# A change to a kernel

A Trainium2 kernel in raw Bass. Each change is traced through the code before it is run; then its result is given, and at the end why.

## The inputs

From the reference program:

~~~python
D_MODEL = 1024
BATCH = 1
SEQ = 128
DEPTH = 1
DEC_BATCH = 1
DEC_SEQ = 512
PAST_LEN = 128
GRID_W = 64
EPS = 1e-6
FOURIER_GROUPS = 8
FOURIER_GROUP_DIM = 128
FOURIER_DIM = FOURIER_GROUPS * FOURIER_GROUP_DIM
D_INNER = 2 * D_MODEL
HEAD_DIM = 64
N_HEADS = D_INNER // HEAD_DIM
N_GROUPS = 4
HEADS_PER_GROUP = N_HEADS // N_GROUPS
D_STATE = 128
GN = N_GROUPS * D_STATE
CONV_DIM = D_INNER + 2 * GN
CONV_W = 5
CHUNK = 128
COL_Z = FOURIER_DIM
COL_XBC = COL_Z + D_INNER
COL_DT = COL_XBC + CONV_DIM
COL_GATE = COL_DT + 2 * N_HEADS
D_IN_PROJ = COL_GATE + 2 * D_MODEL
PEER_HEADS = 8
N_KEYS = 128
N_EXPERTS = N_KEYS * N_KEYS
D_KEY = 256
HALF_KEY = D_KEY // 2
TOPK = 16
TOKEN_BLOCK = 128
kernel_name = 'hybrid_fnet_ssd_peer_diffusion_step'
_drawn_inputs = setup_inputs
def setup_inputs(seed: int = 0) -> dict:
    key = jax.random.key(seed)
    ks = jax.random.split(key, 32)
    f32 = jnp.float32
    nrm = lambda k, shape, s: jax.random.normal(k, shape, f32) * s
    dt0 = jnp.exp(jax.random.uniform(ks[14], (DEPTH, 2, N_HEADS), f32, np.log(1e-3), np.log(1e-1)))
    return {
        'x_prompt': nrm(ks[0], (BATCH, SEQ, D_MODEL), 1.0),
        'x_sample': nrm(ks[1], (DEC_BATCH, DEC_SEQ, D_MODEL), 1.0),
        'state_ssd': nrm(ks[2], (DEC_BATCH, DEPTH, 2, N_HEADS, HEAD_DIM, D_STATE), 0.1),
        'c': nrm(ks[3], (DEC_BATCH, D_MODEL), 1.0),
        'c_ctx': nrm(ks[4], (D_MODEL,), 1.0),
        'w_ada': nrm(ks[5], (DEPTH, D_MODEL, 6 * D_MODEL), 0.3 * D_MODEL ** -0.5),
        'b_ada': nrm(ks[6], (DEPTH, 6 * D_MODEL), 0.02),
        'norm_mix_pre': 1.0 + nrm(ks[7], (DEPTH, D_MODEL), 0.02),
        'norm_mix_post': 1.0 + nrm(ks[8], (DEPTH, D_MODEL), 0.02),
        'norm_ffn_pre': 1.0 + nrm(ks[9], (DEPTH, D_MODEL), 0.02),
        'norm_ffn_post': 1.0 + nrm(ks[10], (DEPTH, D_MODEL), 0.02),
        'w_in': nrm(ks[11], (DEPTH, D_MODEL, D_IN_PROJ), D_MODEL ** -0.5),
        'w_conv': nrm(ks[12], (DEPTH, CONV_W, CONV_DIM), CONV_W ** -0.5),
        'b_conv': nrm(ks[13], (DEPTH, CONV_DIM), 0.02),
        'a_log': jnp.log(jax.random.uniform(ks[15], (DEPTH, 2, N_HEADS), f32, 1.0, 16.0)),
        'dt_bias': dt0 + jnp.log(-jnp.expm1(-dt0)),
        'd_skip': 1.0 + nrm(ks[16], (DEPTH, 2, N_HEADS), 0.1),
        'ssd_norm': 1.0 + nrm(ks[17], (DEPTH, D_INNER), 0.02),
        'w_fourier': nrm(ks[18], (DEPTH, FOURIER_DIM, D_MODEL), FOURIER_DIM ** -0.5),
        'w_ssd_out': nrm(ks[19], (DEPTH, D_INNER, D_MODEL), D_INNER ** -0.5),
        'w_out': nrm(ks[20], (DEPTH, D_MODEL, D_MODEL), D_MODEL ** -0.5),
        'peer_query': nrm(ks[21], (DEPTH, D_MODEL, PEER_HEADS * D_KEY), D_MODEL ** -0.5),
        'peer_sub_keys': nrm(ks[22], (DEPTH, PEER_HEADS, 2, N_KEYS, HALF_KEY), HALF_KEY ** -0.5),
        'peer_u': nrm(ks[23], (DEPTH, N_EXPERTS, D_MODEL), D_MODEL ** -0.5),
        'peer_v': nrm(ks[24], (DEPTH, N_EXPERTS, D_MODEL), D_MODEL ** -0.5),
    }
def setup_inputs(seed=0):
    import zlib
    import numpy as np
    out = dict(_drawn_inputs(seed))
    spreads = {}
    factors = {'state_ssd': 3.555,
     'norm_mix_post': 4.766,
     'norm_ffn_post': 8.0,
     'd_skip': 2.868,
     'ssd_norm': 4.597}
    for name, (base, spread) in spreads.items():
        noise = np.random.default_rng([zlib.crc32(name.encode()), seed]).standard_normal(out[name].shape)
        drawn = base * np.exp(spread * noise) if base else spread * noise
        out[name] = __import__('jax').numpy.asarray(drawn.astype(out[name].dtype))
    for name, factor in factors.items():
        out[name] = (out[name] * factor).astype(out[name].dtype)
    return out
~~~

## The kernel

This version passes the check below. Parts that the changes do not touch are left out, as marked.

~~~python
from contextlib import ExitStack, contextmanager
import numpy as np
import concourse.bass as bass
from concourse import mybir
from concourse.bass import ds
# ... lines 6 to 11 stand in the diff
AX = mybir.AxisListType
P = 128
D = 1024
KT = D // P
NT = 5
LAT = (NT - 1) * P
TOK = NT * P
HEADS, HD, NG = 32, 64, 4
HG = HEADS // NG
# ... lines 21 to 28 left out
PH, TOPK, NKEY = 8, 16, 128
EPS = 1e-6
GELU_C, GELU_A = float(np.sqrt(2 / np.pi)), 0.044715
NEG = -1e30
LOWEST = -3.0e38
NS = NT * PH
# ... lines 35 to 37 left out
STAGES = ("GB0", "SO0", "SO1", "GB1", "SO2", "SO3", "WO0", "WO1")
# ... lines 39 to 75 left out
def out_product(t, j):
    return Q["l", "WO0"] + 2 * WO_ORDER.index(t) + j
def query_unit(half, pair):
    return half + 4 * pair if half < 4 else 2 * half + pair
def unit_user(n):
    half, pair = (n % 4, n // 4) if n < 8 else divmod(n, 2)
    return 2 * (half // 2) + pair
T_NORM1, T_XB, T_YC, T_MC, T_HC, T_YL, T_ML, T_HL = 0, 10, 38, 42, 44, 46, 62, 70
XB_UNITS = 7
EVEN = LAT // 2 + 1
LEAD = 20
# ... lines 87 to 93 stand in the diff
    places = [(name, i) for name in WITH if name[:2] != "WO" for i in range(4)]
    for name, i in places + [(name, i) for i in range(4) for name in ("WO0", "WO1")]:
        at[name, i] = []
        while done >= TOPK * (s + 1):
            at[name, i].append(s)
            s += 1
        done += WITH[name][i]
    return at, s, done
GATES, GATES_DONE, STEPS_DONE = gates_before()
PICKS = PH * TOPK
APART, WHOLE = (1, 2), (3, 4)
GATHERED = 3 * PICKS
APART_LEAD = 40
V_ROWS, U_ROWS, LATE_ROWS = (0, 1, 2, 3), (4, 5, 6, 7), (6, 7, 8, 9)
def row_slot(kind, k):
    j = k - PICKS
# ... lines 110 to 115 left out
ROW_ORDER = ([row for j in range(PICKS + LEAD) for row in [("u", j)] * (j < PICKS) + [("v", j - LEAD)] * (j >= LEAD)]
             + [row for j in range(2 * PICKS + APART_LEAD)
                for row in [("u", PICKS + j)] * (j < 2 * PICKS) + [("v", PICKS + j - APART_LEAD)] * (j >= APART_LEAD)])
def turns(slots):
    seen, number, before = {}, [], []
    for k, slot in enumerate(slots):
        before.append(seen.get(slot, (0, None))[1])
        seen[slot] = (seen.get(slot, (0, None))[0] + 1, k)
        number.append(seen[slot][0])
    return number, before
# ... lines 126 to 136 stand in the diff
HOTS = 2
IN_TABLE = 16
FEATURES = 6
CODE_ROWS = FEATURES * IN_TABLE + 2
IN_BUILD = 44
APART_BUILD = [(u + 1) * IN_BUILD // UNITS - u * IN_BUILD // UNITS for u in range(UNITS)]
APART_BETWEEN = 104
HALF = NKEY // 2
# ... lines 145 to 149 left out
          + [("v", HALF + i) for i in SECOND_ORDER])
B_SLOT = ([n % NSLOT for n in range(HALF)] + [n % NSLOT for n in range(2 * HALF)] + [n % NSLOT for n in range(HALF)])
B_TURN, B_BEFORE = turns(B_SLOT)
B_NUMBER = {blk: n for n, blk in enumerate(BLOCKS)}
U_ORDER = FIRST_ORDER + [HALF + i for i in SECOND_ORDER]
S_NUMBER = {i: n for n, i in enumerate(U_ORDER)}
def after_step(n):
    return 16 * n + 24
# ... lines 158 to 164 stand in the diff
    for n in range(2 * PH):
        step = after_step(n)
        if step + 8 < START_1:
            where = ("first", GATES_FIRST[n])
        elif step < START_BETWEEN:
            where = ("build", max(0, step - START_1) * UNITS // sum(APART_BUILD))
        elif step < START_LAST:
            where = ("between", (step - START_BETWEEN) * HALF // APART_BETWEEN)
        else:
            where = ("last",)
        at.setdefault(where, []).append(PH + n)
# ... lines 176 to 180 left out
def mults_at():
    at = {}
    for n in range(HALF):
        at.setdefault(START_BETWEEN + (MULT_LAG + n) * APART_BETWEEN // HALF, []).append(n)
# ... lines 185 to 188 left out
NORM_STEP = max(PICKS + APART_LEAD, START_LAST)
NORM_TOPS = PH + min((pair[0] for j, pair in APART_TOP_AT.items() if j > NORM_STEP), default=2 * PH)
# ... lines 191 to 226 left out
        start, before = self.n, self.marks
# ... lines 228 to 232 left out
def layer_kernel(nc, a, outs):
    y_out, st_out = outs
    with ExitStack() as ctx:
        def sb(name, shape, dt=F32):
            return ctx.enter_context(nc.sbuf_tensor(name, shape, dt))
# ... lines 238 to 240 left out
        shp = sb("shape_consts", [P, 7, P])
        sel = sb("sel_sb", [P, HEADS])
        ident, tri, ones = shp[:, 0, :], [shp[:, 1, :], shp[:, 2, :]], shp[:, 3, :]
        identb = sb("identb", [P, P], BF16)
        maskb = sb("maskb", [P, 2, P], BF16)
        eps = sb("eps", [P, 1])
        cond = sb("cond_sb", [P, KT, 2])
        adab = sb("adab_sb", [P, 48])
        mod = sb("mod", [P, 48, 2])
        norms = sb("norms_sb", [P, 4, KT])
        scl = sb("scl", [P, 4, KT, 2])
        ssdn = sb("ssdn_sb", [P, 16])
        convw = sb("convw_sb", [P, 24, TAPS])
        convb = sb("convb_sb", [P, 24])
        hrow = sb("hrow", [P, 3, 2 * HEADS])
        dsum = sb("dsum", [P, HEADS])
# ... lines 257 to 263 stand in the diff
        def at(kb, n):
            o = int(kb * KB)
            assert o + n <= 200 * KB, (kb, n)
            return arena[:, o:o + n]
        tab = at(189, 7 * NT * 64).rearrange("p (i t h) -> p i t h", i=7, t=NT)
        dt_, dA, ncs, ecs, ecd, dtd, tmp = (tab[:, i] for i in range(7))
        wdt = at(197.75, KT * 64).rearrange("p (k h) -> p k h", k=KT)
        hT = at(0, KT * TOK).rearrange("p (k t) -> p k t", k=KT)
        ring = [at(20 + 16 * s, 16 * KB) for s in range(2)]
# ... lines 273 to 343 left out
            return mix_c if t == 0 else mix_l[:, t - 1, :]
        def x1(t):
            return x1_c if t == 0 else x1_l[:, t - 1, :]
        def row(kind, t):
            return rows[kind][1 if t else 0]
        score_w = at(76, 2 * 16 * P).rearrange("p (t n) -> p t n", t=2)
        score_a = [at(kb, 2 * P) for kb in (*range(142, 150), *range(158, 162), 127.25, 128.25, 129.25, 130.25)]
        rowbuf = [at(kb, D) for kb in (166, 170, 174, 186, 92, 96, 190, 194, 110, 114)]
        pv_c, pv_a = at(135.25, D), [at(16, D), at(178, D)]
# ... lines 353 to 359 stand in the diff
        squares = at(135.25, 4 * PICKS)
        code_lhs = at(139.25, IN_TABLE * P // 2).bitcast(BF16).rearrange("p (n k) -> p n k", n=IN_TABLE)
        code_rhs = [at(kb, IN_TABLE * P // 2).bitcast(BF16).rearrange("p (g c) -> p g c", c=UNIT * P) for kb in (40, 143.25)]
        hot_i = [at(kb, UNIT * P).rearrange("p (t i) -> p t i", t=UNIT) for kb in (132.25, 134.25)]
        hot_j = [at(36 + 2 * i, UNIT * P) for i in range(HOTS)]
        staged = [at(20 + 8 * i, HALF * IN_GROUP).rearrange("p (i t) -> p i t", i=HALF) for i in range(2)]
        gates_in = [at(131.25 + 4 * i, GROUPS * CHUNK * IN_GROUP).rearrange("p (g i t) -> p g i t", g=GROUPS, i=CHUNK)
                    for i in range(2)]
        blocks = [at(20 + 4 * i, D) for i in range(NSLOT)]
        Aw = at(44, HALF * 2 * P).rearrange("p (i t) -> p i t", i=HALF)
        def entries(which, n, count=1):
            first = PICKS
            got = tables_c[which][:, n:n + count] if n < first else tables_a[which][:, n - first:n - first + count]
            return got.bitcast(I32) if which == 0 else got
        IDX, DTAB, WTAB = range(3)
        scratch = at(118, 6 * KB)
        sw2 = at(118, 256).rearrange("p (h n) -> p h n", h=2)
# ... lines 377 to 386 stand in the diff
        pstat = small[:, 10].rearrange("p (w i) -> p w i", w=8)
        esum_a, sums_w = small[:, 11, TOPK:], small[:, 8, TOPK:]
        iota = shp[:, 6, :]
        S = {}
        def s(name):
            if name not in S:
                S[name] = sem(name)
            return S[name]
        NAMES = ("consts_in cond_in cond_rows_in cond_rows_ready x_in pos_in w_free ada_free ada_dots ada_dots_2 cond_rows_2_in cond_rows_2_ready dtT_full dtT_out tr_act tm_full tm_free tr_full tr_free cond_ready ada_rows ada_done coef_ready "
# ... lines 396 to 400 left out
                 "keys_in keys_l_in fq_full fq_out fs_full fs_out sc_full sc_free topk_done topw_done ge_done w_done u_used "
# ... lines 402 to 417 left out
        CONSTS = ["shp", "sel", "ada_b", "norms", "ssd_norm", "conv_w", "conv_b", "a_log", "dt_bias", "d_skip"]
# ... lines 419 to 423 left out
        def _(sp):
# ... lines 425 to 433 left out
            for dst, name in ((shp, "shp"), (sel, "sel"), (adab, "ada_b"), (norms, "norms"), (ssdn, "ssd_norm"),
# ... lines 435 to 478 left out
            def slot_free(n):
# ... lines 480 to 487 left out
                elif who == "l" and name[:2] == "WO":
                    sp.wait_ge(s("tm_full"), q_end("l", "WO1") - (name == "WO0"))
# ... lines 490 to 509 left out
            for name in ("Z2", "Z3", "FO0", "FO1", "GA0", "GA1", "GB0", "SO0", "SO1", "GB1"):
# ... lines 511 to 515 left out
            for name in ("SO2", "SO3", "WO0", "WO1"):
# ... lines 517 to 519 left out
            for name in ("FO0", "FO1", "GA0", "GA1", "Z0", "Z1", "Z2", "Z3", "GB0", "SO0", "SO1", "GB1", "SO2", "SO3"):
                load_tail("l", name)
            sp.wait_ge(s("tm_full"), q_end("l", "GB1"))
            sp.dma_start(x1_l, a["x"][P:, :].rearrange("(t p) c -> p t c", p=P)).then_inc(s("x1_in"), 16)
            load_tail("l", "WO0")
            load_tail("l", "WO1")
# ... lines 526 to 529 left out
            sp.wait_ge(s("tm_full"), q_end("l", "WO1"))
# ... lines 531 to 544 left out
            def load_block(n):
# ... lines 546 to 549 left out
                src = a["peer_ut"][i] if kind == "u" else a["peer_v"][NKEY * i:NKEY * i + NKEY, :]
# ... lines 551 to 558 left out
            sp.wait_ge(s("topk_done"), PH + 6)
# ... lines 560 to 580 left out
        def _(pe):
# ... lines 582 to 681 left out
            def scan_group(g, overlap):
                def beside(i):
                    xbc_tile(g + 1, i) if overlap else fourier_tile(i)
                beside(0)
# ... lines 686 to 692 left out
                beside(1)
# ... lines 694 to 699 left out
                for k, (d, c) in enumerate(STATES):
                    if k == 3:
                        beside(2)
# ... lines 703 to 706 left out
                def decay_rows(u):
                    c, hq = divmod(u, 2)
                    for d in range(2):
# ... lines 710 to 713 left out
                        mm(b[:, :], identb[:], maskb[:, d, :].unsqueeze(1).broadcast_to([P, 4, P]),
                           start=True, stop=False, skip_group_check=True)
                        for j in range(4):
                            last = mm(b[:, j * P:(j + 1) * P],
                                      selg[0:96, 4 * hq + j:4 * hq + j + 1].broadcast_to([96, P]), csT[0:96, c, d, :],
# ... lines 719 to 724 left out
                for u in range(2 * NT):
# ... lines 726 to 730 left out
                    if not overlap and u in FOURIER_BESIDE:
                        beside(FOURIER_BESIDE[u])
# ... lines 733 to 771 left out
            def row_units(u, kinds, who):
                for kind in kinds:
                    for h in range(2):
                        if u >= 2:
                            pe.wait_ge(s("row_free"), u - 1)
                        for i in range(4):
# ... lines 778 to 780 left out
                            last = mm(bank[6 + h][:, i * P:(i + 1) * P], col.broadcast_to([P, P]), ident, start=True, stop=True)
# ... lines 782 to 827 left out
            job("c", "GB1", h_lhs)
            job("c", "SO2", y_lhs, 16, 256)
            job("c", "SO3", y_lhs, 16, 256)
            pe.wait_ge(s("coef_ready"), 5)
            row_units(0, (0, 1), 0)
            pe.wait_ge(s("gt_used"), g_end("c", "SO3"))
# ... lines 834 to 845 left out
            pe.wait_ge(s("tm_free"), q_end("c", "WO1"))
# ... lines 847 to 886 left out
            job("l", "GB1", h_lhs)
            job("l", "SO2", y_lhs, 16, 256)
            job("l", "SO3", y_lhs, 16, 256)
            row_units(8, (0, 1, 2, 3), 1)
            pe.wait_ge(s("row_free"), 16)
            for t in LAT4:
                pe.wait_ge(s("gt_used"), G["l", "SO3"] + t)
# ... lines 894 to 939 left out
            pe.wait_ge(s("tm_free"), q_end("l", "WO1"))
# ... lines 941 to 951 left out
            for half in range(4, 2 * PH):
# ... lines 953 to 956 left out
            scores(PH - 1)
# ... lines 958 to 987 left out
            def v_block(i):
# ... lines 989 to 993 left out
                for t in range(2):
                    for half in range(2):
                        last = mm(bank[2 * t + half][:, :], Aw[:, i % HALF, t * P:t * P + P], v[:, 512 * half:512 * half + 512],
                                  start=(i == 0), stop=(i == NKEY - 1), skip_group_check=True)
                last.then_inc(s("av_done"), 1)
            pe.wait_ge(s("fs_out"), 2 * PH)
# ... lines 1000 to 1019 left out
        def _(act):
# ... lines 1021 to 1146 left out
            def take_so(who, name):
                for i, t in enumerate(TILES[who]):
                    between(who, name, i)
# ... lines 1150 to 1152 left out
            def take_gb(who, name, before):
                for i, t in enumerate(TILES[who]):
                    between(who, name, i)
# ... lines 1156 to 1167 left out
            def gates(item):
                act.wait_ge(s("u_used"), (item + 1) * TOPK)
                if item >= PH:
                    e, g_ = entries(DTAB, item * TOPK, TOPK), entries(WTAB, item * TOPK, TOPK)
                    A(e, e, ACT.Exp, accum_out=esum_a[:, item - PH:item - PH + 1])
# ... lines 1173 to 1178 left out
            def between(who, name, i):
                if who == "l":
                    for item in GATES.get((name, i), []):
                        gates(item)
# ... lines 1183 to 1236 left out
            take_gb("c", "GB1", "SO1")
            take_so("c", "SO2")
            take_so("c", "SO3")
# ... lines 1240 to 1259 left out
            for i, t in enumerate(LAT4):
                between("l", "FO0", i)
                take(Q["l", "FO0"] + i, a_out(t, slice(0, 512)), ACT.Copy)
            for i, t in enumerate(LAT4):
                between("l", "FO1", i)
                take(Q["l", "FO1"] + i, a_out(t, slice(512, 1024)), ACT.Copy)
            for j in range(2):
                for i in range(4):
                    between("l", f"GA{j}", i)
                    gate("l", f"GA{j}", i, ACT.Sigmoid)
            for j in range(4):
                for i in range(4):
                    between("l", f"Z{j}", i)
# ... lines 1273 to 1277 left out
            for t in LAT4:
                square_y(t, 3)
            root(slice(31, 35), ROOT_Y["l"])
            act.wait_ge(s("topk_done"), PH)
            take_gb("l", "GB0", None)
            turned_l(3)
            act.wait_ge(s("rstdy"), 2)
            take_so("l", "SO0")
            take_so("l", "SO1")
# ... lines 1287 to 1292 stand in the diff
                take_turned(T_ML + u, mTl[:, 4 * h:4 * h + 4, t * P:(t + 1) * P])
            def take_h2(n):
                t = WO_ORDER[n]
                for h in range(2):
                    u = T_HL + 2 * n + h
                    act.wait_ge(s("tr_full"), u + 1)
                    A(h2Tp[t // 2 - (t % 2 == 0)][:, 4 * h:4 * h + 4, (t + 1) % 2 * P:((t + 1) % 2 + 1) * P],
                      bank[5 + u % 2][:, :].rearrange("p (k t) -> p k t", k=4), ACT.Copy).then_inc(s("tr_free"), 1)
            def norms_of(n):
                t = WO_ORDER[n]
# ... lines 1303 to 1308 stand in the diff
                between("l", "WO1", n)
                take_wo("l", "WO1", t, n)
                norms_of(n)
                if n >= 2:
                    take_h2(n - 2)
            def take_queries(half, pairs=(0, 1)):
                for pair in pairs:
                    n = query_unit(half, pair)
# ... lines 1317 to 1320 left out
            def take_scores(h):
# ... lines 1322 to 1325 left out
                for t in range(2):
                    last = A(score_a[PH * t + h], bank[4 + (2 * h + 1) % 4][:, 256 * t:256 * t + 256], ACT.Copy)
# ... lines 1328 to 1335 left out
            late = list(range(GATES_DONE, PH))
# ... lines 1337 to 1346 left out
            for half in range(4, 2 * PH):
# ... lines 1348 to 1350 left out
            take_scores(PH - 1)
            def take_s(n, i):
                act.wait_ge(s("s_full"), n + 1)
                if i >= HALF:
                    act.wait_ge(s("av_done"), i - HALF + 1)
                elif i == 32:
                    act.wait_ge(s("topw_done"), 2 * PH)
                elif i == 48:
                    act.wait_ge(s("u_used"), PICKS + 30)
# ... lines 1360 to 1366 stand in the diff
                    act.wait_ge(s("topw_done"), 2 * PH)
                    ij = ij_all.rearrange("p (w t) k -> p w t k", w=2)
                    by_index = features.rearrange("p t (w c) k -> p w t c k", w=2)
                    A(by_index[:, :, :, 0, :], ij, ACT.Copy)
                    A(d_w, d_w, ACT.Exp).then_inc(s("ew_done"), 1)
                    act.wait_ge(s("squares_done"), 1)
                    A(by_index[:, :, :, 1, :], squares.rearrange("p (w t k) -> p w t k", w=2, t=2), ACT.Copy).then_inc(s("high_done"), 1)
                for item in APART_GATES.get(("first", n), []):
                    gates(item)
# ... lines 1376 to 1404 left out
            for n, i in enumerate(SECOND_ORDER):
                take_s(HALF + n, HALF + i)
                for item in APART_GATES.get(("between", n), []):
                    gates(item)
            for n, item in enumerate(APART_GATES.get(("last",), [])):
                gates(item)
                if n == 0:
                    act.wait_ge(s("vc_used"), 2 * PICKS)
# ... lines 1413 to 1416 left out
            act.wait_ge(s("av_done"), NKEY)
            act.wait_ge(s("topk_done"), 3 * PH)
# ... lines 1419 to 1430 left out
            act.wait_ge(s("vc_used"), 3 * PICKS)
# ... lines 1432 to 1435 left out
        def _(pool):
            TT = nc.gpsimd.tensor_tensor
# ... lines 1438 to 1442 left out
            with pool.Fori(0, NG) as g:
# ... lines 1444 to 1446 left out
                for k, (d, c) in enumerate(STATES):
                    if k < 4:
                        wait_alone(pool, s("tr_free"), g * XB_UNITS + T_XB + TURN.index(c) + 1)
                    TT(xd[:, k, :].rearrange("p (r w) -> p r w", r=HG), x8[c],
                       dtd[:, c, ds(g * HG + 32 * d, HG)].unsqueeze(2).broadcast_to([P, HG, HD]),
                       ALU.mult).then_inc(s("xd_ready"), 1)
                def decay_dt(u):
# ... lines 1454 to 1456 left out
                    TT(eb, eb, dt_[:, c, ds(g * HG + 32 + 4 * hq, 4)].unsqueeze(2).broadcast_to([P, 4, P]),
                       ALU.mult).then_inc(s("eb_ready"), 1)
                def x_skip(c):
                    wait_alone(pool, s("y_free"), g * NT + c + 1)
                    TT(xD.rearrange("p (r w) -> p r w", r=HG), x8[c],
                       dsum[:, ds(g * HG, HG)].unsqueeze(2).broadcast_to([P, HG, HD]),
# ... lines 1463 to 1492 left out
            for j in range(CSTEPS):
                if j < PICKS:
# ... lines 1495 to 1502 left out
            def rows_of_apart(n):
                for _ in range(n):
# ... lines 1505 to 1507 left out
                    if j < 2 * PICKS:
                        if j % TOPK == 0:
                            pool.wait_ge(s("topk_done"), PH + j // TOPK + 1)
# ... lines 1511 to 1515 left out
                        u_row(PICKS + j)
                    if j >= APART_LEAD:
                        v_row(PICKS + j - APART_LEAD)
# ... lines 1519 to 1529 left out
            rows_of_apart(START_BETWEEN - START_1)
            for j in range(START_BETWEEN, ASTEPS):
                rows_of_apart(1)
                if j == START_BETWEEN + 12:
# ... lines 1534 to 1542 left out
        def _(dve):
            for nm in ("y_free",):
                dve.nop().then_inc(s(nm), 1)
            V = nc.vector
            TT, TS, STT, CP = V.tensor_tensor, V.tensor_scalar, V.scalar_tensor_tensor, V.tensor_copy
            ch = Chain(dve, s("dve"))
            def rstd(cols, n, std_sem, var_sem, turn=1):
                TS(cols, cols, 1.0 / n, EPS, ALU.mult, ALU.add).then_inc(s(var_sem), 1)
                dve.wait_ge(s(std_sem), turn)
# ... lines 1552 to 1560 stand in the diff
            CP(maskb[:], shp[:, 4:6, :]).then_inc(s("identb_ready"), 1)
            TT(dsum[:], hrow[:, 2, 0:HEADS], hrow[:, 2, HEADS:], ALU.add)
            dve.wait_ge(s("x_in"), 16)
            dve.wait_ge(s("pos_in"), 16)
            for t in range(1, NT):
                TT(x0[:, t, :], x0[:, t, :], pos0[:, t - 1, :], ALU.add).then_inc(s("x_ready"), 1)
            dve.wait_ge(s("ssq1"), NT)
            rstd(stat[:, 0:NT], D, "std1", "var1")
            ch(V.reciprocal(stat[:, 0:NT], stat[:, 0:NT]))
            dve.wait_ge(s("x_ready"), NT - 1)
            for t in range(NT):
                TS(x0[:, t, :], x0[:, t, :], stat[:, t:t + 1], None, ALU.mult).then_inc(s("xn_ready"), 1)
            def modulation(b, first, end):
                ch(TT(mod[:, first:end], bank[b][:, 0:2 * (end - first)].rearrange("p (m c) -> p m c", c=2),
                      adab[:, first:end].unsqueeze(2).broadcast_to([P, end - first, 2]), ALU.add))
            def one_plus(i, m, n):
                return STT(scl[:, i], mod[:, m * 8:m * 8 + 8, :], 1.0, norms[:, n, :].unsqueeze(2).broadcast_to([P, KT, 2]),
                           ALU.add, ALU.mult)
            blocks_left = iter(range(DOTS_TO - DOTS_FROM))
            def ada_dots(count):
                for i in [next(blocks_left) for _ in range(count)]:
# ... lines 1582 to 1584 left out
                    for c in range(2):
                        last = V.tensor_tensor_reduce(out=(dot_out[i % 2], dot_rows[i % DOT_SLOTS])[c], in0=dot_rows[i % DOT_SLOTS], in1=cond_rows[:, c, :], scale=1.0,
                                                      scalar=0.0, op0=ALU.mult, op1=ALU.add,
# ... lines 1588 to 1593 left out
            for t in range(NT):
                who, u = 1 if t else 0, T_NORM1 + 2 * t
                dve.wait_ge(s("tr_full"), u + 1)
                for k in range(4):
                    last = TS(hT[:, k, t * P:(t + 1) * P], bank[5][:, k * P:(k + 1) * P],
                              scl[:, 0, k, who:who + 1], mod[:, SH1 * 8 + k, who:who + 1], ALU.mult, ALU.add)
# ... lines 1600 to 1607 left out
            all5 = lambda r: r.unsqueeze(1).broadcast_to([P, NT, 64])
            ch(TT(v, b7, all5(hrow[:, 1, :]), ALU.add))
            STT(tmp, v, -1.0, v, ALU.mult, ALU.min).then_inc(s("v_ready"), 1)
            TS(dt_, v, 0.0, None, ALU.max)
            ch(TS(hrow[:, 0, :], hrow[:, 0, :], -1.0, None, ALU.mult))
            dve.wait_ge(s("softp"), 1)
            ch(TT(dt_, dt_, tmp, ALU.add))
            TT(dA, dt_, all5(hrow[:, 0, :]), ALU.mult).then_inc(s("dA_ready"), 1)
            dve.wait_ge(s("cs_full"), 1)
            ch(TS(ncs, b7, -1.0, None, ALU.mult))
            TT(tmp, b0, ncs, ALU.add).then_inc(s("tmc_ready"), 1)
            parts = csb.rearrange("p t d k h -> p (t d) k h")
            left = dtd.rearrange("p t (d h) -> p (t d) h", d=2)
            ch(CP(parts[:, :, 0, :], ncs.rearrange("p t (d h) -> p (t d) h", d=2)))
            ch(TT(left, ncs.rearrange("p t (d h) -> p (t d) h", d=2), parts[:, :, 0, :], ALU.subtract))
            ch(CP(parts[:, :, 1, :], left))
            ch(TT(left, left, parts[:, :, 1, :], ALU.subtract))
            ch(CP(parts[:, :, 2, :], left))
            V.memset(selg[:], 0.0).then_inc(s("csb_ready"), 1)
            dve.wait_ge(s("exps_ready"), 3)
            TT(dtd, dt_, tmp, ALU.mult).then_inc(s("tabs_ready"), 1)
            for lo, hi in ((0, 2), (130, 134), (646, 648)):
                last = V.memset(cin[:, :, lo:hi], 0.0)
            ch(last)
            dve.wait_ge(s("tabs_ready"), 1)
            def convolve(g, i):
# ... lines 1634 to 1639 left out
                ch(TS(o, cin[:, i % 2, 0:644], w(0), convb[:, ds(tile, 1)], ALU.mult, ALU.add))
                for k in range(1, TAPS):
                    last = STT(o, cin[:, i % 2, k:k + 644], w(k), o, ALU.mult, ALU.add)
# ... lines 1643 to 1645 left out
            def scan_group(g, overlap):
                CP(selg[:], selb[:, ds(g * HG, HG)]).then_inc(s("dAg_ready"), 1)
                for n, t in enumerate(TURN):
                    dve.wait_ge(s("tr_full"), g * XB_UNITS + T_XB + n + 1)
                    CP(xtok[:, t, :], bank[5 + n % 2][:, :]).then_inc(s("tr_free"), 1)
                convolve(g, 5)
                dve.wait_ge(s("tr_full"), g * XB_UNITS + T_XB + 6)
                CP(Btok[:, 0:4, :], bank[6][:, :].rearrange("p (t c) -> p t c", t=4)).then_inc(s("tr_free"), 1)
                dve.wait_ge(s("tr_full"), g * XB_UNITS + T_XB + 7)
                CP(Btok[:, 4, :], bank[5][:, 0:P]).then_inc(s("tr_free"), 1)
# ... lines 1656 to 1658 left out
                per_head = lambda table, c, d: table[:, c, ds(g * HG + 32 * d, HG)].unsqueeze(2).broadcast_to([P, HG, HD])
                dve.wait_ge(s("h0_in"), g * 32 + 32)
                dve.wait_ge(s("tr_free"), g * XB_UNITS + T_XB + 7)
                for k, (d, c) in enumerate(STATES):
                    if c:
# ... lines 1664 to 1668 left out
                        TT(there, there, bank[k % 2][:, :], ALU.add).then_inc(s("st_free"), 1)
                    else:
                        dve.wait_ge(s("st_full"), g * 8 + k + 1)
                        CP(cst[:, d, :], bank[k % 2][:, :]).then_inc(s("st_free"), 1)
                    if k == 2 and overlap:
                        convolve(g + 1, 1)
                def chunk_out(c):
# ... lines 1676 to 1678 left out
                    if c:
# ... lines 1680 to 1682 left out
                        ch(TT(yt, yt, xD, ALU.add))
                        ch(TT(yc, yc, yt, ALU.add))
                    else:
                        ch(CP(yc, xD))
                    TT(yc, yc, bank[5 + c % 2][:, :], ALU.add).then_inc(s("y_free"), 1)
                dve.wait_ge(s("cb_done"), g + 1)
                for u in range(2 * NT):
# ... lines 1690 to 1692 left out
                    ch(TT(ef, ef, dt_[:, c, ds(g * HG + 4 * hq, 4)].unsqueeze(2).broadcast_to([P, 4, P]), ALU.mult))
                    dve.wait_ge(s("eb_ready"), g * 10 + u + 1)
                    ch(TT(ef, ef, eb, ALU.add))
                    if u >= 2:
                        dve.wait_ge(s("y_full"), g * 10 + u)
                    TT(Mm[:, u % 2], ef, cbT[:, c, :].unsqueeze(1).broadcast_to([P, 4, P]),
# ... lines 1699 to 1710 left out
            def add_bias(first, end):
                ch(TT(mod[:, first:end], mod[:, first:end], adab[:, first:end].unsqueeze(2).broadcast_to([P, end - first, 2]),
                      ALU.add))
            def times_norm(i, m, n):
                return TT(scl[:, i], mod[:, m * 8:m * 8 + 8, :], norms[:, n, :].unsqueeze(2).broadcast_to([P, KT, 2]), ALU.mult)
# ... lines 1716 to 1718 left out
            CP(csT[0:96, 0:4].rearrange("p t d l -> p (t d l)"), bank[5][0:96, :].bitcast(BF16))
            CP(csT[0:96, 4].rearrange("p d l -> p (d l)"), bank[6][0:96, :].bitcast(BF16)[:, 0:2 * P]).then_inc(s("csT_ready"), 1)
# ... lines 1721 to 1723 left out
            def times_z(who, j):
                for i, t in enumerate(TILES[who]):
# ... lines 1726 to 1729 left out
                    beside(who, f"Z{j}", i)
            def times_ga(who, j):
                for i, t in enumerate(TILES[who]):
# ... lines 1733 to 1736 left out
                    beside(who, f"GA{j}", i)
            def merge(who, name):
                j = int(name[-1])
                for i, t in enumerate(TILES[who]):
# ... lines 1741 to 1745 left out
                    TT(ao, ao, g_, ALU.add).then_inc(s("gt_used"), 1)
                    beside(who, name, i)
            def rstd(cols, n, turn):
                TS(cols, cols, 1.0 / n, EPS, ALU.mult, ALU.add).then_inc(s("var"), 1)
                dve.wait_ge(s("std"), turn)
                ch(V.reciprocal(cols, cols))
            def rstd_y(first, end, turn):
                dve.wait_ge(s("sq_done"), max(SQ_Y[t, 3] for t in range(first, end)))
                cols = stat[:, 30 + first:30 + end]
                ch(V.tensor_reduce(cols, stat[:, 10 + 4 * first:10 + 4 * end].rearrange("p (t j) -> p t j", j=4), AX.X, ALU.add))
                TS(cols, cols, 1.0 / DI, EPS, ALU.mult, ALU.add).then_inc(s("var"), 1)
                dve.wait_ge(s("std"), turn)
                V.reciprocal(cols, cols).then_inc(s("rstdy"), 1)
            def add_mix(t):
                dve.wait_ge(s("tm_free"), (out_product(t, 1) if t else Q["c", "WO1"]) + 1)
                dve.wait_ge(s("sq_done"), SQ_M[t, 1])
                cols = stat[:, 46 + t:47 + t]
                ch(TT(cols, stat[:, 36 + 2 * t:37 + 2 * t], stat[:, 37 + 2 * t:38 + 2 * t], ALU.add))
                rstd(cols, D, ROOT_M[t])
                ch(STT(mix(t), mix(t), cols, row(0, t), ALU.mult, ALU.mult))
                TT(x1(t), x1(t), mix(t), ALU.add).then_inc(s("x1_done"), 1)
            def make_h2(t, tmp_, dst):
# ... lines 1768 to 1770 left out
                TT(dst, tmp_, row(2, t), ALU.add).then_inc(s("h2_ready"), 1)
            def best16(vals, idx, src, src2):
                ch(V.max(vals[:, 0:8], src))
                V.max_index(idx[:, 0:8], vals[:, 0:8], src)
                ch(V.match_replace(src2, vals[:, 0:8], src, LOWEST))
                ch(V.max(vals[:, 8:16], src2))
                ch(V.max_index(idx[:, 8:16], vals[:, 8:16], src2))
            def scores_of(item):
                t, h = divmod(item, PH)
# ... lines 1780 to 1783 left out
                src = (score_c[:, h * 256:h * 256 + 256] if t == 0 else score_a[item - PH] if t in APART
                       else score_w[:, t - 3, h * 256:h * 256 + 256])
                return src.rearrange("p (h n) -> p h n", h=2)
            def top(*items):
                n = len(items)
                views = [x[:, 0:2 * n * TOPK].rearrange("p (h q k) -> p h q k", h=2, q=n) for x in (v16s, i16s, tijs, picks)]
                v16, i16, tij, pick = views
                flat = lambda x: x[:, 0:2 * n * TOPK].rearrange("p (g k) -> p g k", g=2 * n)
                tv, tp = (x[:, 0:n * TOPK].rearrange("p (q k) -> p q k", q=n) for x in (tvs, tps))
                cand = cands[:, 0:256 * n].rearrange("p (q a b) -> p q a b", q=n, a=TOPK)
                for q, item in enumerate(items):
# ... lines 1795 to 1801 stand in the diff
                    best16(tv[:, q, :], tp[:, q, :], cands[:, 256 * q:256 * q + 256], cand2)
                t, h = divmod(items[0], PH)
                over = (d_w[:, :, TOPK * h:TOPK * h + TOPK] if t in WHOLE else
                        entries(DTAB, items[0] * TOPK, n * TOPK).rearrange("p (q k) -> p q k", q=n))
# ... lines 1806 to 1820 stand in the diff
            def u_dot(k):
                item, m = divmod(k, TOPK)
                slot = row_slot("u", k)
                to = dots[item % 2][:, m:m + 1] if item < PH else entries(WTAB, k)
                dve.wait_ge(row_in[slot], 16 * ROW_TURN[ROW_NUMBER["u", k]])
                V.tensor_tensor_reduce(out=rowbuf[slot], in0=rowbuf[slot], in1=h2c if item < PH else h2a[:, item // PH - 1, :],
                                       scale=1.0, scalar=0.0, op0=ALU.mult, op1=ALU.add, accum_out=to).then_inc(s("u_used"), 1)
            def weights(item):
                dve.wait_ge(s("ge_done"), item + 1)
                if item < PH:
                    ch(V.reciprocal(erec, esum))
                    STT(entries(WTAB, item * TOPK, TOPK), ge, erec, ex, ALU.mult, ALU.mult).then_inc(s("w_done"), 1)
                else:
                    w = entries(WTAB, item * TOPK, TOPK)
                    ch(V.reciprocal(erec, esum_a[:, item - PH:item - PH + 1]))
                    ch(STT(w, w, erec, entries(DTAB, item * TOPK, TOPK), ALU.mult, ALU.mult))
            def v_add(k):
                slot, w = row_slot("v", k), entries(WTAB, k)
                pv = pv_c if k < PICKS else pv_a[k // PICKS - 1]
                dve.wait_ge(row_in[slot], 16 * ROW_TURN[ROW_NUMBER["v", k]])
                if k % PICKS == 0:
                    TS(pv, rowbuf[slot], w, None, ALU.mult).then_inc(s("vc_used"), 1)
                else:
                    dve.wait_ge(s("vc_used"), k)
                    STT(pv, rowbuf[slot], w, pv, ALU.mult, ALU.add).then_inc(s("vc_used"), 1)
            def context_step(j):
                if j < PH * TOPK:
# ... lines 1848 to 1861 left out
            def beside(who, name, i):
                if who == "l":
                    context_steps(WITH[name][i])
            dots_left = iter(enumerate(LATE_DOTS))
            def late_dots(count):
                for n, m in [next(dots_left) for _ in range(count)]:
                    dve.wait_ge(dot_2_in[n % DOT_SLOTS], 16 * (n // DOT_SLOTS + 1))
                    dve.wait_ge(s("ada_dots_2"), n)
                    for c in range(2):
                        to = (dot_out_2, dot_rows_2[n % DOT_SLOTS])[c]
                        last = V.tensor_tensor_reduce(out=to, in0=dot_rows_2[n % DOT_SLOTS], in1=cond_rows_2[c], scale=1.0,
                                                      scalar=0.0, op0=ALU.mult, op1=ALU.add, accum_out=mod[:, m, c:c + 1])
# ... lines 1874 to 1892 left out
            def put_fourier(f):
# ... lines 1894 to 1897 left out
                TT(ft[:, EVEN:LAT][:, ::-1], even, odd, ALU.add)
                CP(ft[:, 0:EVEN:EVEN - 1], b[:, 0:EVEN:EVEN - 1])
                CP(FT[:, f, 0:P], bank[2 + f % 2][:, 0:P]).then_inc(s("d2_free"), 1)
            for f in range(KT):
# ... lines 1902 to 1904 left out
                CP(Pq[:, f % 2, LAT:], bank[(7, 4)[f % 2]][:, 0:2 * P]).then_inc(s("d1_dve"), 1)
# ... lines 1906 to 1924 left out
            for j in range(2):
                for i in range(4):
                    beside("l", f"FO{j}", i)
            for j in range(2):
                times_ga("l", j)
            for j in range(4):
                times_z("l", j)
            rstd_y(1, NT, ROOT_Y["l"])
            for i in range(4):
                beside("l", "GB0", i)
            merge("l", "SO0")
            merge("l", "SO1")
            for i in range(4):
# ... lines 1938 to 1943 stand in the diff
                last = TT(x1(t), x1(t), pos1[:, t - 1, :], ALU.add)
            ch(last)
            dve.wait_ge(s("row_free"), 16)
            for n, t in enumerate(WO_ORDER):
                beside("l", "WO0", n)
                add_mix(t)
                beside("l", "WO1", n)
                make_h2(t, mix(t), h2a[:, t - 1, :] if t in APART else mix(t))
            asteps = iter(range(ASTEPS))
            def apart_steps(n):
                for _ in range(n):
# ... lines 1955 to 1957 left out
                    if j < 2 * PICKS:
                        u_dot(PICKS + j)
                    if j >= APART_LEAD:
                        if j % TOPK == APART_LEAD % TOPK:
                            weights(PH + (j - APART_LEAD) // TOPK)
                        v_add(PICKS + j - APART_LEAD)
                    if j in APART_TOP_AT:
                        if APART_TOP_AT[j][0] == NORM_TOPS - PH:
                            dve.wait_ge(s("pv_done"), 2)
                        top(*(PH + n for n in APART_TOP_AT[j]))
# ... lines 1968 to 1971 left out
            def result(t, pv, gain, done, n):
                dve.wait_ge(s("pv_done"), done)
                ch(V.reciprocal(pstat[:, n, 2:3], pstat[:, n, 1:2]))
                ch(STT(pv, pv, pstat[:, n, 2:3], gain, ALU.mult, ALU.mult))
                TT(x1(t), pv, x1(t), ALU.add).then_inc(s("out_ready"), 1)
            def results_whole():
                for t in WHOLE:
                    dve.wait_ge(s("pv_done"), 2 + t)
                    ch(V.reciprocal(pstat[:, t, 2:3], pstat[:, t, 3:4]))
# ... lines 1981 to 1984 left out
                    TT(x1(t), pv_a[0], x1(t), ALU.add).then_inc(s("out_ready"), 1)
            def weigh_whole():
                dve.wait_ge(s("ew_done"), 1)
                by_head = d_w.rearrange("p t (h k) -> p (t h) k", h=PH)
                ch(V.tensor_reduce(sums_w, by_head, AX.X, ALU.add))
                ch(V.reciprocal(sums_w, sums_w))
                TT(by_head, by_head, sums_w.unsqueeze(2).broadcast_to([P, 2 * PH, TOPK]), ALU.mult).then_inc(s("gw_done"), 1)
# ... lines 1992 to 1997 left out
                   ALU.mult).then_inc(s("g_done"), 1)
            def build():
                for u in range(UNITS):
                    apart_steps(APART_BUILD[u])
                    gate_unit(u)
            context_steps(AHEAD_OF_SEARCH)
            for h in range(PH):
                top(3 * PH + h, 4 * PH + h)
# ... lines 2006 to 2012 stand in the diff
            all_ij = ij_all.rearrange("p g k -> p (g k)")
            TT(squares, all_ij, all_ij, ALU.mult).then_inc(s("squares_done"), 1)
            apart_steps(SOFTMAX_AT)
            weigh_whole()
            dve.wait_ge(s("high_done"), 1)
            by_index = features.rearrange("p t (w c) k -> p w t c k", w=2)
            TT(by_index[:, :, :, 2, :], squares.rearrange("p (w t k) -> p w t k", w=2, t=2), by_index[:, :, :, 1, :],
               ALU.subtract).then_inc(s("features_done"), 1)
            apart_steps(APART_EARLY - SOFTMAX_AT)
# ... lines 2022 to 2024 left out
def shape_constants():
    f = np.float32
    i = np.arange(P)
    shp = np.zeros((P, 7, P), f)
    shp[:, 0] = np.eye(P)
    shp[:, 1] = i[:, None] <= i[None, :]
    shp[:, 2] = i[:, None] >= i[None, :]
    shp[:, 3] = 1
    shp[:, 6] = i[None, :]
    sel = np.where((i[:, None] < 96) & (i[:, None] % HEADS == np.arange(HEADS)[None, :]), -1.0, 0.0).astype(f)
    shp[:, 4] = np.where(i[:, None] <= i[None, :], 0, NEG)
    shp[:, 5] = np.where(i[:, None] >= i[None, :], 0, NEG)
# ... lines 2037 to 2045 left out
    return {"shp": shp, "sel": sel, "chm": chm.astype(f), "posm": (np.concatenate([np.cos(angl)[:, :EVEN], np.sin(angl)[:, 1:EVEN - 1]], 1) / np.sqrt(LAT)).astype(f),
# ... lines 2047 to 2062 left out
def layout(i):
# ... lines 2064 to 2085 left out
    out["peer_ut"] = i["peer_u"][0].reshape(NKEY, NKEY, KT, P).transpose(0, 3, 2, 1).reshape(NKEY, P, KT * NKEY)
# ... lines 2087 to 2101 left out
~~~

## The check

Each version is built for the chip and then run in the instruction-level simulator with its race detector on. The run must end, and the outputs must be finite and agree with the reference within bounds. A version can fail by a data race, a semaphore race, a deadlock, NaN or inf, wrong values, a read of memory that it has not written, or a refusal by the build. The simulator fills memory that was never written with NaN and refuses most reads of bytes that still belong to an earlier tile. The race detector takes semaphore waits and drains, with what follows from them, as order. Queue order serves between TensorE's matmuls and transposes, except in the row-tile case below; on another engine it does not order a compute instruction's write after an earlier compute instruction's read, whatever the distance. It also counts as data races, when nothing orders them, two engines on one PSUM bank and 32-partition quadrant, reads included; two matmuls from different row tiles of one tiling mode into one bank and quadrant; and two Pool instructions in which different Q7 cores both read or both write the same 16 partitions, the cores being counted from each operand's start partition. A wait on an engine's compute instruction covers its earlier compute instructions. Most reads of SBUF or PSUM bytes last written under another tensor's name are refused, padding included.

## Change 1, to the kernel above

~~~diff
--- before.py
+++ after.py
@@ -6,6 +6,7 @@
 F32 = mybir.dt.float32
 BF16 = mybir.dt.bfloat16
 U32 = mybir.dt.uint32
+U16 = mybir.dt.uint16
 I32 = mybir.dt.int32
 ACT = mybir.ActivationFunctionType
 ALU = mybir.AluOpType
@@ -87,7 +88,8 @@
 CSTEPS = PH * TOPK + LEAD
 WITH = {"FO0": (0, 1, 1, 0), "FO1": (2, 2, 2, 2), "GA0": (2, 2, 2, 2), "GA1": (2, 2, 2, 2), "Z0": (2, 2, 2, 2), "Z1": (2, 2, 2, 2),
         "Z2": (3, 2, 3, 2), "Z3": (3, 2, 3, 2), "GB0": (3, 3, 3, 3), "SO0": (3, 2, 3, 2), "SO1": (3, 2, 3, 2),
-        "GB1": (3, 3, 3, 3), "SO2": (3, 2, 3, 2), "SO3": (2, 2, 2, 2), "WO0": (1, 1, 1, 1), "WO1": (1, 1, 1, 1)}
+        "GB1": (3, 3, 3, 3), "SO2": (3, 2, 3, 2), "SO3": (2, 2, 2, 2), "POS": (5, 0, 0, 0),
+        "WO0": (1, 1, 1, 1), "WO1": (1, 1, 1, 1)}
 TOPS_AT = {2: (2, 3), 14: (4, 5), 26: (6, 7)}
 def gates_before():
     at, done, s = {}, 0, 0
@@ -126,11 +128,11 @@
 ROW_TURN, ROW_BEFORE = turns([row_slot(kind, k) for kind, k in ROW_ORDER])
 ROW_NUMBER = {row: n for n, row in enumerate(ROW_ORDER)}
 ASTEPS = 2 * PICKS + APART_LEAD
-AHEAD_OF_SEARCH = 8
-CTX_BESIDE = (4, 4, 0, 0, 0, 0, 0, 0)
-APART_BESIDE = (0, 0, 0, 0, 8, 8, 8, 8)
-APART_TOP_BESIDE = {2: (0, 1), 6: (2, 3)}
-APART_EARLY = 34
+AHEAD_OF_SEARCH = 11
+CTX_BESIDE = (0, 0, 0, 0, 0, 0, 0, 0)
+APART_BESIDE = (0, 0, 6, 6, 8, 8, 8, 8)
+APART_TOP_BESIDE = {1: (0, 1), 5: (2, 3)}
+APART_EARLY = 32
 SOFTMAX_AT = 10
 UNITS = 64
 UNIT = 4
@@ -158,7 +160,7 @@
 START_1 = sum(APART_BESIDE) + APART_EARLY
 START_BETWEEN = START_1 + sum(APART_BUILD)
 START_LAST = START_BETWEEN + APART_BETWEEN
-APART_TOP_AT = {42 if n == 4 else 51 if n == 6 else 16 * n - 14: (n, n + 1) for n in range(4, 2 * PH, 2)}
+APART_TOP_AT = {42 if n == 4 else 51 if n == 6 else max(16 * n - 14, START_BETWEEN): (n, n + 1) for n in range(4, 2 * PH, 2)}
 GATES_FIRST = (28, 36, 51)
 def gates_of_apart():
     at = {}
@@ -257,7 +259,8 @@
         selb = sb("selb", [P, HEADS], BF16)
         selg = sb("selg", [P, HG], BF16)
         stat = sb("stat", [P, 64])
-        places = sb("places", [P, 4, TOPK], U32)
+        places = sb("places", [P, 2, TOPK], U32)
+        key_place, shifts = places[:, 0, :], places[:, 1, 0:2].bitcast(F32)
         masks = sb("masks", [P, 2, TOPK], U32)
         KB = 256
         arena = sb("arena", [P, 200 * KB])
@@ -353,7 +356,7 @@
         tables_c = [at(125.75 + 0.5 * i, PICKS) for i in range(3)]
         tables_a = [at(kb, 2 * PICKS) for kb in (198, 199, 108)]
         ij_w = [at(kb, 2 * PICKS).rearrange("p (t n) -> p t n", t=2) for kb in (139.25, 140.25)]
-        ij_all = at(139.25, 4 * PICKS).rearrange("p (g n) -> p g n", g=4)
+        ij_all = at(139.25, 2 * PICKS).bitcast(BF16).rearrange("p (g n) -> p g n", g=4)
         d_w = at(109, 2 * PICKS).rearrange("p (t n) -> p t n", t=2)
         turned_w = at(131.25, 2 * P)
         features = at(132.25, FEATURES * P).bitcast(BF16).rearrange("p (t f k) -> p t f k", t=2, f=FEATURES)
@@ -377,10 +380,11 @@
         cands, cand2 = at(119, 512), at(121, 256)
         small = at(124, 12 * 32).rearrange("p (i n) -> p i n", i=12)
         four = at(122, 4 * 64).rearrange("p (i n) -> p i n", i=4)
-        v16s, i16s, tijs, picks = four[:, 0], four[:, 1].bitcast(U32), four[:, 2].bitcast(U32), four[:, 3]
+        v16s, i16s, tijs, picks = four[:, 0], four[:, 1].bitcast(U32), four[:, 2].bitcast(U32), four[:, 3].bitcast(BF16)
         small64 = at(124, 64)
         tvs, tps = small64[:, 0:32], small64[:, 32:64].bitcast(U32)
-        i16fs = small[:, 2].bitcast(BF16)
+        i16fs = small[:, 2].bitcast(U16)
+        tij16s = small[:, 3:5].rearrange("p a b -> p (a b)").bitcast(U16)
         dots = [small[:, 7, 0:TOPK], small[:, 11, 0:TOPK]]
         ge, ex = small[:, 7, TOPK:], small[:, 8, 0:TOPK]
         esum, erec = small[:, 9, 0:1], small[:, 9, 1:2]
@@ -1287,6 +1291,7 @@
             take_gb("l", "GB1", "SO1")
             take_so("l", "SO2")
             take_so("l", "SO3")
+            between("l", "POS", 0)
             take_rows(8, (0, 1, 2, 3), 1)
             for u in range(8):
                 t, h = divmod(u, 2)
@@ -1303,6 +1308,7 @@
                 root(slice(46 + t, 47 + t), ROOT_M[t])
                 square_x1(t)
                 root(slice(51 + t, 52 + t), ROOT_N[t])
+            between("l", "POS", 1)
             for n, t in enumerate(WO_ORDER):
                 between("l", "WO0", n)
                 take_wo("l", "WO0", t, n)
@@ -1360,7 +1366,7 @@
                 A(Aw[:, i % HALF, :], bank[4 + n % 2][:, 0:2 * P], ACT.Gelu_apprx_tanh).then_inc(s("s_out"), 1)
             for n, i in enumerate(FIRST_ORDER):
                 take_s(n, i)
-                if n == 8:
+                if n == 1:
                     act.wait_ge(s("vc_used"), PICKS)
                     tile_norm(0, pv_c, h2c)
                 if n == 35:
@@ -1552,9 +1558,9 @@
             dve.wait_ge(s("consts_in"), 16 * len(CONSTS))
             CP(identb[:], ident)
             CP(selb[:], sel[:])
-            row16 = shp[:, 6, 0:TOPK].unsqueeze(1).broadcast_to([P, 2, TOPK])
-            CP(places[:, 2:4, :], row16)
-            TS(places[:, 0:2, :], row16, float(TOPK), None, ALU.mult)
+            TS(key_place, shp[:, 6, 0:TOPK], float(NKEY), None, ALU.mult)
+            V.memset(shifts[:, 0:1], float(NKEY // TOPK))
+            V.memset(shifts[:, 1:2], float(NKEY))
             V.memset(masks[:, 0, :], TOPK * (TOPK - 1))
             V.memset(masks[:, 1, :], TOPK - 1)
             V.memset(eps[:], EPS)
@@ -1795,7 +1801,7 @@
                     src = scores_of(item)
                     for half in range(2):
                         best16(v16[:, half, q, :], i16[:, half, q, :], src[:, half, :], sw2[:, half, :])
-                CP(i16fs[:, 0:2 * n * TOPK], i16s[:, 0:2 * n * TOPK])
+                TT(flat(i16fs), flat(i16s), key_place.unsqueeze(1).broadcast_to([P, 2 * n, TOPK]), ALU.add)
                 ch(TT(cand, v16[:, 0].unsqueeze(3).broadcast_to([P, n, TOPK, TOPK]),
                       v16[:, 1].unsqueeze(2).broadcast_to([P, n, TOPK, TOPK]), ALU.add))
                 for q in range(n):
@@ -1806,15 +1812,19 @@
                 TT(over, tv, tv[:, :, 0:1].broadcast_to([P, n, TOPK]), ALU.subtract)
                 ch(TT(tij, tp.unsqueeze(1).broadcast_to([P, 2, n, TOPK]), masks[:].unsqueeze(2).broadcast_to([P, 2, n, TOPK]),
                       ALU.bitwise_and))
-                e4 = cands[:, 0:256 * n].bitcast(BF16).rearrange("p (g k m) -> p g k m", g=2 * n, m=TOPK)
-                place = places[:, 0:4:3 - n, :]
-                ch(TT(e4, place.unsqueeze(2).broadcast_to([P, 2 * n, TOPK, TOPK]),
-                      flat(tijs).unsqueeze(3).broadcast_to([P, 2 * n, TOPK, TOPK]), ALU.is_equal))
-                ch(TT(e4, e4, flat(i16fs).unsqueeze(2).broadcast_to([P, 2 * n, TOPK, TOPK]), ALU.mult))
+                twice = tij16s[:, 0:4 * n * TOPK].rearrange("p (h q c) -> p h q c", h=2, c=2)
+                ch(TT(twice, tijs[:, 0:2 * n * TOPK].rearrange("p (h q) -> p h q", h=2).unsqueeze(3).broadcast_to([P, 2, n * TOPK, 2]),
+                      shifts.unsqueeze(2).unsqueeze(3).broadcast_to([P, 2, n * TOPK, 2]), ALU.mult))
+                e4 = cands[:, 0:256 * n].bitcast(U16).rearrange("p (g k m) -> p g k m", g=2 * n, m=TOPK)
+                by_two = [P, 2 * n, TOPK, TOPK // 2, 2]
+                ch(TT(e4.rearrange("p g k (m c) -> p g k m c", c=2),
+                      flat(i16fs).rearrange("p g (m c) -> p g m c", c=2).unsqueeze(2).broadcast_to(by_two),
+                      tij16s[:, 0:4 * n * TOPK].rearrange("p (g k c) -> p g k c", g=2 * n, c=2).unsqueeze(3).broadcast_to(by_two),
+                      ALU.bitwise_xor))
                 if t in WHOLE:
-                    V.tensor_reduce(ij_all[:, :, TOPK * h:TOPK * h + TOPK], e4, AX.X, ALU.add).then_inc(s("topw_done"), n)
+                    V.tensor_reduce(ij_all[:, :, TOPK * h:TOPK * h + TOPK], e4, AX.X, ALU.min).then_inc(s("topw_done"), n)
                 else:
-                    ch(V.tensor_reduce(flat(picks), e4, AX.X, ALU.add))
+                    ch(V.tensor_reduce(flat(picks), e4, AX.X, ALU.min))
                     half = picks[:, 0:n * TOPK], picks[:, n * TOPK:2 * n * TOPK]
                     STT(entries(IDX, items[0] * TOPK, n * TOPK), half[0], float(NKEY), half[1],
                         ALU.mult, ALU.add).then_inc(s("topk_done"), n)
@@ -1938,6 +1948,7 @@
                 beside("l", "GB1", i)
             merge("l", "SO2")
             merge("l", "SO3")
+            beside("l", "POS", 0)
             dve.wait_ge(s("x1_in"), 16)
             dve.wait_ge(s("pos1_in"), 16)
             for t in LAT4:
@@ -2006,7 +2017,7 @@
                 context_steps(CTX_BESIDE[h])
                 if h in APART_TOP_BESIDE:
                     top(*(PH + n for n in APART_TOP_BESIDE[h]))
-                if h == 6:
+                if h == 5:
                     result(0, pv_c, row(3, 0), 1, 0)
                 apart_steps(APART_BESIDE[h])
             dve.wait_ge(s("topw_done"), 2 * PH)
~~~

### Trace

**1. Hunks in diff order.**
- `U16` dtype name.
- `WITH` gains `"POS": (5,0,0,0)`, a new place for context steps and gates.
- `AHEAD_OF_SEARCH` 8→11, `CTX_BESIDE` all zero, `APART_BESIDE` (0,0,6,6,8,8,8,8), apart tops at h=1 and 5, `APART_EARLY` 32.
- `APART_TOP_AT` takes a max with `START_BETWEEN`.
- `places` shrinks to [P,2,16], with views `key_place` (U32) and `shifts` (F32).
- `ij_all` is BF16 at 139.25 over 256 words.
- `picks` BF16, `i16fs` U16, new `tij16s` on rows 3 and 4 of `small`.
- ScalarE: `between("l","POS",0/1)`, and `tile_norm(0,…)` moves from n==8 to n==1.
- VectorE constants; `top` selects by xor and min; `beside("l","POS",0)`; `result(0,…)` moves from h==6 to h==5.

**2. Are all context steps still consumed?** The old `WITH` sums to 132: 124 through SO3, then 8 in WO0/WO1. 132+8+8 = 148 = `CSTEPS`. The new count is 137+11+0 = 148. The count agrees.

**3. Gates around POS.** `gates_before` tests `done` before adding. At ("POS",0) done is 124 and item 7 needs 128, so nothing is placed. At ("POS",1) done is 129, so item 7 lands there. ScalarE calls `between("l","POS",1)`, so the gate is not lost, and (POS,2) and (POS,3) are empty. `GATES_DONE` stays 8 and `late` is empty.

Can it hang? The gate waits `u_used` ≥ 128. VectorE's `beside("l","POS",0)` runs j=124..128, which includes `u_dot(127)`. Its v rows are 104..108, of item 6. The body of `context_step` is partly left out, but `LEAD` is 20, so item 7's first v row is k=112, at j=132. The steps after POS are WO0,0:129, WO1,0:130, WO0,1:131, WO1,1:132. Item 7's gate precedes ScalarE's WO loop, so `ge_done` arrives without ScalarE first needing VectorE's WO work. This closes.

**4. New constants.** `key_place` = 128·m, m=0..15, as U32 from `TS(key_place, …, float(NKEY), …)`. `shifts` gets 8.0 and 128.0 through an F32 view of the same tensor `places`. `places[:,1,0:2]` is written in full before use, and `places[:, 0:4:3 - n, :]` is removed along with its rows. The first `top` comes after many `ch` waits, which cover these writes.

**5. Is the selection arithmetic exact?** `i16fs` = index + 128·place, at most 127+1920 = 2047, which fits U16 and is exact in VectorE's fp32. `tij` half 0 is `tp & 240` = 16a, times 8 = 128a. Half 1 is `tp & 15` = b, times 128 = 128b. Index bits are 0–6 and place bits 7–10. The xor gives ((place^a)<<7)|index: below 128 only at the matching place, at least 128 elsewhere. `ALU.min` therefore returns the index. The Trainium skill, on DVE raw-bit mode, states that XOR passes raw bits and that a uint16 stream is zero-extended and its low 16 bits written back. An index up to 127 is exact in BF16. `half[0]*128 + half[1]` is at most 16383, computed in fp32 and written to I32. The values are right.

**6. Shapes for n=2.** `i16fs`: 32 words = 64 U16, all used. `tij16s`: 64 words = 128 U16 = 4·2·16. `twice` is [P,2,32,2]; `shifts` broadcasts over the last two dims, so half 0 gets 8 and half 1 gets 128. `e4` is 512 words = 1024 U16 = 4·16·16. `flat(i16fs)` becomes [P,4,1,8,2] broadcast over k; `tij16s` becomes [P,4,16,1,2] broadcast over m. Group order is (half, item) in both. For n=1 the same formulas give 32 codes and 64 copies.

Is the five-dim xor operand encodable? `e4` is contiguous. The first input merges m and c into steps (16, 0, 1). The second merges g and k into steps (2, 0, 1). Each reduces to at most three element dims. The Trainium skill (SBUF page) describes an operand with `step_elem` pairs in a 4-D layout, and the VectorE operand page speaks of three 3-D patterns for one tensor_tensor layout. After merging, both are met. Whether the builder merges is not printed, which leaves a small risk.

**7. Does `tij16s` meet another tenant?** Rows 3 and 4 of `small` span 124.375–124.625. The printed views use rows 0, 1, 2, 7, 8, 9, 10 and 11. `scratch` ends at 124 and `tables_c` starts at 125.75. No printed owner conflicts.

**8. Hazards inside `top`.** The unchained `TT(flat(i16fs)…)` is followed by `ch(TT(cand…))`, whose wait covers it. The xor waits behind `ch(TT(twice…))`. The previous top's final reduce or `STT` is unchained, but the next top's `ch(V.max…)` waits on a later VectorE instruction before `cands`, `tij16s` or `picks` is rewritten. This closes.

**9. `ij_all` readers.** `[P,4,128]` BF16 fills 256 words. ScalarE copies it to `features`, and `squares` reads it to an fp32 output (127² = 16129). Both follow `topw_done` at 2·PH. `ij_w` has no printed user.

**10. Earlier norm and result.** ScalarE at n==1 waits `vc_used` ≥ 128. VectorE finishes j=137..147 in `context_steps(11)` before the first search, so the wait is met. Only `take_s` for n=0 and 1 precede it, fewer than before. `result(0)` at h=5 waits `pv_done` 1, which this supplies. `squares` overlays `pv_c` (135.25) but is written after the loop and after `result(0)`.

**11. Apart steps in the search.** h2: 0–5, h3: 6–11, h4: 12–19, h5: 20–27, h6: 28–35, h7: 36–43. The rows of j=0 need `topk_done` PH+1, given at h=1; j=32 needs PH+3, given at h=5. Step j=40 now lies in h=7 and calls `weights(8)`, which needs ScalarE's gate at n=28. Could ScalarE be stuck before that? The waits at i==32 (`topw_done` 16, given by h=7's `top` ahead of its apart steps), at i==48 (`u_used` 158, given at j=29) and at n==35 (`squares_done`) all lie after 28. No cycle. j=42 still follows j=40, so sync's wait for PH+6 keeps its relation to that gate.

Slot change: j=34 and 35 now precede the last whole search. The row-slot rule and Pool's waits there are left out, so nothing is concluded from them.

**12. Later gates.** START_1=76, START_BETWEEN=120, START_LAST=224. `weights(9)` at j=56 needs gate n=36, after n=35, whose `squares_done` is already issued. `weights(10)` at j=72, now in the early part, needs gate n=51 and `u_used` 176, met at j=47. Item 11: `max(0,−4)` gives unit 0, for j=88. Items 12 and 13: units 17 and 40, for j=104 and 120. Item 14: between 0, for j=136. Item 20: between 59, for j=232.

Tops 8 and 9 at j=120 precede row j=128; the others at 146, 178 and 210 precede 160, 192 and 224. `NORM_TOPS` stays 24. No dictionary keys collide.

**13. Weighing.** No certain fault was found. The riskiest new access is the xor with its broadcast pairs; its operands are written in full and ordered by `ch(TT(twice, …))`. What remains is builder acceptance of the dims and of a BF16 min reduction (min does not accumulate), and Pool's unprinted slot waits. The forecast is a pass.

Verdict before the run: it passes the check (chance of passing: 77 in 100).

### Result

The version passed the check. It also gave the right result on a Trainium2 chip.

## Why change 1 passed

A near version deadlocked:

~~~text
DeadlockException: Deadlock detected!
simulate(): machine quiescent with 8 timeline(s) still parked — deadlock:
  Core 0: DVE waits for ACT, ACT waits for DVE.
  The program has branches, so an instruction said to be still to come may never run.
  Core 0: DVE is stuck at I-15265 (Reciprocal, kernel.py:1840): ge_done (Sem192) is 7 and must be >= 8. ACT I-8172 (Activation, kernel.py:1177) would add 1, but comes 149 instructions after I-7924, where ACT is stuck; 15 more instructions would add to it.
[cut]
~~~

From that version to this one:

~~~diff
--- before.py
+++ after.py
@@ -1309,4 +1309,5 @@
                 square_x1(t)
                 root(slice(51 + t, 52 + t), ROOT_N[t])
+            between("l", "POS", 1)
             for n, t in enumerate(WO_ORDER):
                 between("l", "WO0", n)
~~~

The easiest place to break was the handover of gate item 7. With `"POS": (5, 0, 0, 0)`, `gates_before` has `done` = 124 at ("POS", 0) and 129 at ("POS", 1). Its test `done >= TOPK * (s + 1)` therefore first holds for item 7 (128) at ("POS", 1). ScalarE issues a gate of that table only where it calls `between` with its place, so `between("l", "POS", 1)` is the only line that emits item 7.

The gate's wait, `u_used` ≥ 128, is met by VectorE's `beside("l", "POS", 0)`, which runs steps 124 to 128. The gate stands before ScalarE's WO loop, and VectorE needs it only at step 131.

The near version differs by that line alone. Its message shows VectorE at the reciprocal with `ge_done` 7 where 8 is needed, which is `weights(7)`. The increment it names plus "15 more" makes 16, exactly the number of apart gates (items 8 to 23), so item 7's increment was in no stream. ScalarE was likely parked in the WO loop's norms, waiting on VectorE, so the later gates could not stand in.

The deciding rule comes from the code: every place to which `gates_before` assigns an item needs a matching `between` call. The message confirms it.

The trace in hindsight. The forecast was right. Step 3 decided it: it put item 7 at ("POS", 1), found the call that emits it, and set its `u_used` wait of 128 against VectorE's steps up to 128 and item 7's first v row at step 132. The near run bears this out.



The result settles the doubts of steps 6 and 13: the builder took the five-dim broadcast xor and the BF16 min reduction, and the left-out Pool slot waits held. Step 11 rested on left-out lines for the row slots and said so. Step 3 leaned on the partly left-out body of `context_step` for the point where `weights(7)` is called; the near message fits it.

To carry over. When a place is added to a schedule table that two engines walk, recompute which index of that place each work item lands on, and check that the issuing engine calls its hook for that very index before it first needs the consumer's later work.
